# A change to a kernel

A Trainium2 kernel in Tile. Each change is traced through the code before it is run; then its result is given, and at the end why.

## The inputs

From the reference program:

~~~python
D_MODEL = 1024
BATCH = 1
SEQ = 1024
DEPTH = 2
GRID_W = 64
CTX_LEN = 256
EPS = 1e-6
GLA_HEADS = 4
GLA_DK = 32
GLA_DV = 64
GLA_K = GLA_HEADS * GLA_DK
GLA_V = GLA_HEADS * GLA_DV
GATE_RANK = 16
GATE_TEMP = 16.0
GLA_CHUNK = 64
DIFF_HEADS = 4
DIFF_DH = 64
DIFF_DV = 2 * DIFF_DH
DIFF_QK = DIFF_HEADS * 2 * DIFF_DH
DIFF_V = DIFF_HEADS * DIFF_DV
Q_BLOCK = 128
ROPE_BASE = 10000.0
AX_DIM = DIFF_DH // 2
POOL_WINDOWS = (2, 4, 8, 16)
POOL_CH = 64
POOL_W = len(POOL_WINDOWS) * POOL_CH
MIX_WIDTH = GLA_V + DIFF_V + POOL_W
IN_SIZES = (GLA_K, GLA_K, GLA_V, GLA_V, GATE_RANK, GATE_RANK, DIFF_QK, DIFF_QK, DIFF_V, POOL_W)
IN_COLS = GLA_K + GLA_K + GLA_V + GLA_V + GATE_RANK + GATE_RANK + DIFF_QK + DIFF_QK + DIFF_V + POOL_W
N_GROUPS = 4
EXPERTS_PER_GROUP = 4
N_EXPERTS = N_GROUPS * EXPERTS_PER_GROUP
TOP_K = 2
D_EXPERT = 512
MOE_BLOCK = 256
kernel_name = "hybrid_gla_diffattn_pool_hmoe_dit"
~~~

The reference program's inputs, by name, type and shape:

~~~text
x: float32 [1, 1024, 1024]
c: float32 [1, 1024]
ctx: float32 [1, 256, 1024]
c_ctx: float32 [1024]
w_mod: float32 [2, 1024, 6144]
b_mod: float32 [2, 6144]
norm1: float32 [2, 1024]
norm2: float32 [2, 1024]
w_in: float32 [2, 1024, 2592]
w_out: float32 [2, 1024, 1024]
gla_wa2_f: float32 [2, 16, 128]
gla_ba_f: float32 [2, 128]
gla_wa2_b: float32 [2, 16, 128]
gla_ba_b: float32 [2, 128]
gla_norm: float32 [2, 256]
lam_q1: float32 [2, 64]
lam_k1: float32 [2, 64]
lam_q2: float32 [2, 64]
lam_k2: float32 [2, 64]
diff_norm: float32 [2, 512]
pool_w: float32 [2, 4, 64, 64]
pool_scale: float32 [2, 256]
router_wg: float32 [2, 1024, 4]
router_bg: float32 [2, 4]
router_we: float32 [2, 1024, 16]
router_be: float32 [2, 16]
exp_w1: float32 [2, 16, 1024, 512]
exp_w3: float32 [2, 16, 1024, 512]
exp_w2: float32 [2, 16, 512, 1024]
final_norm: float32 [1024]
~~~

## The kernel

This version passes the check below. Parts that the changes do not touch are left out, as marked.

~~~python
import math
from contextlib import ExitStack
from itertools import chain
import concourse.bass as bass
import concourse.tile as tile
from concourse import mybir
from concourse._compat import with_exitstack
F32 = mybir.dt.float32
F32R = mybir.dt.float32r
BF16 = mybir.dt.bfloat16
I32 = mybir.dt.int32
U32 = mybir.dt.uint32
AF = mybir.ActivationFunctionType
OP = mybir.AluOpType
# ... lines 15 to 17 left out
P = 128
D = 1024
KD = D // P
NCTX = 256
NLAT = 1024
OUT = (P + NLAT, D)
NTOK = NCTX + NLAT
CT = NCTX // P
NTILE = NTOK // P
SCRATCH = 8192
DEPTH = 2
EPS = 1e-6
GH, GDK, GDV = 4, 32, 64
DH, DHD, DDV = 4, 64, 128
NG, EPG = 4, 4
NE = NG * EPG
DE = 512
NUNIT = 12
POOL_WINDOWS = (2, 4, 8, 16)
VGA = 304
N_TG = 14
G_QG, G_KG, G_OG, G_PL, G_KD, G_QD = 0, 1, 2, 4, 6, 10
C_ID, C_MF, C_MB, C_UF, C_UB, C_LT, C_BO = 0, 128, 256, 384, 514, 644, 772
# ... lines 41 to 48 left out
def backbone_kernel(ctx: ExitStack, tc: tile.TileContext, x, ctx_in, cond, w_mod, b_mod, norm1, norm2, w_in_t, w_in_vg,
# ... lines 50 to 53 left out
    def split(hi, lo, src, eng=None):
        nc.scalar.activation(out=hi, in_=src, func=AF.Copy)
        (eng or nc.vector).tensor_tensor(out=lo, in0=src, in1=hi.bitcast(F32), op=OP.subtract)
    def mm3(o, lh, ll, rh, rl, start, stop):
        nc.tensor.matmul(o, lhsT=lh, rhs=rh, start=start, stop=False)
        nc.tensor.matmul(o, lhsT=lh, rhs=rl, start=False, stop=False)
        nc.tensor.matmul(o, lhsT=ll, rhs=rh, start=False, stop=stop)
# ... lines 61 to 75 left out
        for _ in range(3):
# ... lines 77 to 92 left out
    dram = ctx.enter_context(tc.tile_pool(name="dram", bufs=1, space=DRAM))
    cs = cpool.tile([P, C_END], F32, name="cs")
    ident = cs[:, C_ID:C_ID + P]
# ... lines 96 to 117 left out
    h2s = dram.tile([NTOK, D], F32, name="h2s")
# ... lines 119 to 126 left out
    NB = 3
    for l in range(depth):
        last = l == DEPTH - 1
        lam_init = 0.8 - 0.6 * math.exp(-0.3 * l)
        t0 = CT if last else 0
        tiles = list(range(t0, NTILE))
        cap = NTOK if not last else NLAT
        ns = NE * cap
        lst = ctx.enter_context(ExitStack())
        lp = lst.enter_context(tc.tile_pool(name=f"lp{l}", bufs=1))
        slots = dram.tile([ns, 3], F32, name=f"slots{l}")
        if l > 0:
            nc.scalar.dma_start(out=slots, in_=slot0[0:ns, :])
        cnt_i = lp.tile([P, NE], I32, name="cnt_i")
        ix = lp.tile([P, NB * NE], I32, name="ix")
        sw = lp.tile([P, NB * NE], F32, name="sw")
        yx = lp.tile([P, NB * NE], I32, name="yx")
# ... lines 144 to 146 left out
        sva = lp.tile([P, NTILE, 2, 4], F32, name="sva")
        di = lp.tile([P, NTILE, 2], I32, name="di")
# ... lines 149 to 151 left out
        gp = gst.enter_context(tc.tile_pool(name=f"gla_in{l}", bufs=1, side="right", reuse_waits="tile"))
# ... lines 153 to 159 left out
        with ExitStack() as st:
            st.enter_context(tc.manual_schedule())
            hp = st.enter_context(tc.tile_pool(name=f"hT{l}", bufs=1, side="right", reuse_waits="tile"))
            hh, hl, xf, zf = {}, {}, {}, {}
            wp = st.enter_context(tc.tile_pool(name=f"wr{l}", bufs=2, reuse_waits="tile"))
# ... lines 165 to 170 left out
                    raw = wp.tile([P, 4 * VGA], F32, name="raw", tag="raw", bufs=3)
# ... lines 172 to 194 left out
            with ExitStack() as st1:
                sp = st1.enter_context(tc.tile_pool(name=f"s1{l}", bufs=2, reuse_waits="tile"))
                vp = st1.enter_context(tc.tile_pool(name=f"v1{l}", bufs=1, reuse_waits="tile"))
                pb = st1.enter_context(tc.tile_pool(name=f"pb{l}", bufs=1, space=PSUM))
# ... lines 199 to 255 left out
                        sq = sp.tile([P, D], BF16, name="sq", tag="stg")
# ... lines 257 to 266 left out
                        tp = pb.tile([P, 2, 256], F32, name="tp", tag="tp", bufs=3)
# ... lines 268 to 272 left out
                            hf = sp.tile([P, 4, 256], F32, name="hf", tag="hf", bufs=2)
# ... lines 274 to 369 left out
                for p_, ci in enumerate(order):
                    off = ci * 256
                    nx = order[p_ + 1] if p_ + 1 < len(order) else None
# ... lines 373 to 414 left out
                seq = [("og", 0), ("vd", 0), ("og", 1), ("vd", 1)]
# ... lines 416 to 451 left out
            gw = st.enter_context(tc.tile_pool(name=f"gw{l}", bufs=2, reuse_waits="tile"))
            gs_ = st.enter_context(tc.tile_pool(name=f"gs{l}", bufs=1, reuse_waits="tile"))
# ... lines 454 to 490 left out
            def gla_decay(i):
# ... lines 492 to 502 left out
                for d, t in enumerate(slot_t[i]):
# ... lines 504 to 511 left out
                    if outs(i)[d]:
                        for h in range(GH):
                            hs = slice(32 * h, 32 * h + 32)
# ... lines 515 to 569 left out
            R = {}
            def hn1(off, n):
                m = n // P
                sq = gsq
# ... lines 574 to 609 left out
            def gla_general():
                nq = [0]
                for d in range(2):
# ... lines 613 to 615 left out
                    for i, t in enumerate((fw, bw)[d]):
# ... lines 617 to 624 left out
                        def wide_q(e_):
                            q_ = qe[nq[0] % 2][0]
                            nq[0] += 1
                            for h in range(GH):
                                hs = slice(32 * h, 32 * h + 32)
                                nc.vector.tensor_tensor(out=q_[hs, h, :], in0=qT[hs, ts_], in1=e_[hs, :], op=OP.mult)
                            return q_
                        if not (last and t < CT):
                            at = gw.tile([P, GH, P], F32, name="gat", tag="am0", bufs=1)
# ... lines 634 to 702 left out
            def ev_rope(dst, sc):
                def f(ps, off, n):
# ... lines 705 to 708 left out
                    if n > m:
                        o = off + m - NCTX
                        cos, sin = rp[:, 0, o:o + n - m], rp[:, 1, o:o + n - m]
                        sw = gw.tile([P, 512], F32, name="sw", tag="sw", bufs=1)[:, 0:n - m]
                        pv, sv = ps[:, m:n], s[:, m:n]
# ... lines 714 to 722 left out
            seq = []
# ... lines 724 to 727 left out
            nb = sum(NLAT if s[2] else NTOK for s in seq)
# ... lines 729 to 784 left out
        with ExitStack() as st:
            ap_ = ast.enter_context(tc.tile_pool(name=f"at{l}", bufs=1, reuse_waits="tile"))
            wk = ast.enter_context(tc.tile_pool(name=f"aw{l}", bufs=2, reuse_waits="tile"))
            pS = pst.enter_context(tc.tile_pool(name=f"pS{l}", bufs=1, space=PSUM, reuse_waits="tile"))
# ... lines 789 to 795 left out
            def pool_ops():
# ... lines 797 to 813 left out
                def edges(i):
                    for so, do, n in seqs:
                        for e in range(2):
                            x0 = so + e * (n - 8)
# ... lines 818 to 866 left out
            def expo(u, m):
# ... lines 868 to 871 left out
                acc = s1a[:, h, t:t + 1] if m == 0 else u["sm"][:, 0:1]
# ... lines 873 to 881 left out
            def transp(u, j0):
# ... lines 883 to 888 left out
                tp = pS.tile([P, 512], F32, name="atp", tag="atp", bufs=1)[:, 0:nn * P]
# ... lines 890 to 892 left out
            def evac(u, j0):
                if ("tp", j0) in u:
                    tp = u["tp", j0]
# ... lines 896 to 901 left out
            def norm_ops(h, oh, part=None):
# ... lines 903 to 907 left out
                lo = NSPL if part == 1 else t0
                hi = NSPL if part == 0 else NTILE
                sl, cl = slice(lo * P, hi * P), slice(lo - t0, hi - t0)
# ... lines 911 to 935 left out
                ds = [lambda off=off, n=n: d(off, n) for off, n in cks]
# ... lines 937 to 952 left out
                    wks[k] = wop.tile([P, 2, NTOK], F32R, name="wk" + nm, tag=nm)[:, :, 0:D]
# ... lines 954 to 966 left out
            NSPL = t0 if last else 4
# ... lines 968 to 1002 left out
            units = []
# ... lines 1004 to 1007 left out
            for i in range(len(order) + 3):
# ... lines 1009 to 1018 left out
                p1, p2, p3 = [units[i - j] if j <= i < len(order) + j else None for j in (1, 2, 3)]
# ... lines 1020 to 1085 left out
            wk = st.enter_context(tc.tile_pool(name=f"ow{l}", bufs=2, reuse_waits="tile"))
# ... lines 1087 to 1129 left out
            T = {}
            def tl(nm, shape, n, dt=F32):
                bufs = 3 if nm in ("eg", "wt", "rbs", "rm", "hot", "eb", "ep", "rj", "ei") else 2 if nm in ("rr", "rw") else 1
                if not n:
                    return wk.tile([P] + shape, dt, name=nm, tag=nm, bufs=bufs)
                return wk.tile([P, 3] + shape[1:], dt, name=nm, tag=nm, bufs=bufs)[:, 0:n]
            def bcx(v, shape):
                return v.to_broadcast([P] + shape)
            def route_a(ts):
# ... lines 1139 to 1145 left out
                ei = tl("ei", [n, 8], n, U32)
# ... lines 1147 to 1189 left out
            def route_mm(ts):
                n, hot, eb, ep, eg, wt, ei = T[ts[0]]
# ... lines 1192 to 1195 left out
            def route_b(ts):
                n, hot, eb, ep, eg, wt, ei, rp_ = T[ts[0]]
                a, b = ts[0], ts[0] + n
                sv = sva[:, a:b]
# ... lines 1200 to 1204 left out
                gs = tl("gs", [n, 1], n)
# ... lines 1206 to 1232 left out
            def route_t(ts, j, eng):
                n, hot, bs, rm = [T[ts[0]][q] for q in (0, 1, 8, 9)]
                t = ts[j]
                R = tl("rr", [2, P], 0)
# ... lines 1237 to 1246 left out
            def route_s(t):
                R, rhs = T["t", t]
                for z in range(2):
                    nc.tensor.matmul(slp, lhsT=R[:, z, :], rhs=rhs[:, z], start=(t == tiles[0] and z == 0), stop=(t == tiles[-1] and z == 1))
            def route_c(ts):
                ei, r_ = [T[ts[0]][q] for q in (6, 10)]
# ... lines 1253 to 1266 left out
            def evac_ops(i, n, yp):
                c = 1 if tiles[i] < CT else 0
                ns_ = slice(n * 512, (n + 1) * 512)
# ... lines 1270 to 1272 left out
                tm, xt, ss = tms[i], xts[i], sss[i]
                nc.vector.tensor_tensor(out=tm[:, ns_], in0=yp, in1=bc["g1", c][:, ns_], op=OP.mult)
                yield
                nc.vector.tensor_tensor(out=xt[:, ns_], in0=xt[:, ns_], in1=tm[:, ns_], op=OP.add)
                sq = wk.tile([P, 512], BF16, name="sq3", tag="sq3")
                nc.scalar.activation(out=sq, in_=xt[:, ns_], func=AF.Square, accum_out=ss[:, n:n + 1])
                yield
                nc.vector.tensor_tensor(out=tm[:, ns_], in0=xt[:, ns_], in1=bc["sc2", c][:, ns_], op=OP.mult)
# ... lines 1281 to 1285 left out
            def fin_ops(i):
                ss = sss[i]
                nc.gpsimd.dma_start(out=xb[(tiles[i] + 1) * P:(tiles[i] + 2) * P, :], in_=xts[i])
                nc.vector.scalar_tensor_tensor(out=ss[:, 0:1], in0=ss[:, 1:2], scalar=1.0 / D, in1=ss[:, 0:1], op0=OP.mult, op1=OP.add)
                y, t = [wk.tile([P, 1], F32, name=nm, tag=nm) for nm in ("r3y", "r3t")]
# ... lines 1291 to 1295 left out
            def h2_out(i):
                c = 1 if tiles[i] < CT else 0
                nc.scalar.activation(out=tms[i], in_=tms[i], func=AF.Copy, scale=sss[i])
                nc.gpsimd.tensor_tensor(out=tms[i], in0=tms[i], in1=bc["sh2", c], op=OP.add)
                nc.gpsimd.dma_start(out=h2s[tiles[i] * P:(tiles[i] + 1) * P, :], in_=tms[i])
            hts = {}
            def turn2(i, j):
                if j == 0:
                    hts[i] = wk.tile([P, KD, P], F32, name="h2T", tag="h2T")
                tp = tpt[j]
                for q in range(4):
                    k = 4 * j + q
                    nc.tensor.transpose(tp[:, q, :], tms[i][:, k * P:(k + 1) * P], ident)
                nc.scalar.activation(out=hts[i][:, 4 * j:4 * j + 4, :], in_=tp, func=AF.Copy)
            def logits(i):
                c = 1 if tiles[i] < CT else 0
                for k in range(KD):
                    nc.tensor.matmul(small[:, 0:20], lhsT=hts[i][:, k, :], rhs=wrt[:, k, :], start=(k == 0), stop=(k == KD - 1))
                nc.vector.scalar_tensor_tensor(out=lg[:, tiles[i], 0:20], in0=small[:, 0:20], scalar=sss[i], in1=cbr[:, c, :],
                                               op0=OP.mult, op1=OP.add)
            def mix_in(i):
                if i >= nt:
                    return
                mh = wk.tile([P, KD, P], F32R, name="mh", tag="mh")
                ml = wk.tile([P, KD, P], F32R, name="ml", tag="ml")
                r0 = tiles[i] * P
                nc.scalar.activation(out=mh, in_=mix[:, :, r0:r0 + P], func=AF.Copy)
                nc.gpsimd.tensor_tensor(out=ml, in0=mix[:, :, r0:r0 + P], in1=mh.bitcast(F32), op=OP.subtract)
                m0[i] = (mh, ml)
            def proj(i, n, ks):
                mh, ml = m0[i]
                for k in ks:
                    mm3(ypt[2 * (i % 2) + n], mh[:, k, :], ml[:, k, :], wks[k][:, 0, n * 512:(n + 1) * 512],
# ... lines 1329 to 1339 left out
            batches = {j[-1]: tiles[j[0]:j[-1] + 1] for j in ([(0, 1), (2, 3), (4, 5), (6, 6), (7, 7)] if last else [(0, 1), (2, 3), (4, 5), (6, 7), (8, 8), (9, 9)])}
            pend = []
            def slot():
                if pend:
                    pend.pop(0)()
            for i in range(1, nt + 1):
# ... lines 1346 to 1352 left out
                if i == 1:
                    for c in ((0,) if last else (1, 0)):
# ... lines 1355 to 1370 left out
                if i < nt:
# ... lines 1372 to 1375 left out
                    if B:
                        route_mm(B)
                        weave(chain(evac_ops(i, 1, ypt[2 * (i % 2) + 1]), fin_ops(i)), route_b(B))
                        pend += route_steps(B, 3, nc.vector if B[-1] == tiles[-2] else nc.gpsimd)
# ... lines 1380 to 1389 left out
            nc.tensor.matmul(small[:, 32:48], lhsT=onesb, rhs=eacc)
            pd = tl("pd", [NB * NE], 0)
            nc.vector.tensor_scalar(out=pd, in0=slp[:, 0, :], scalar1=lane, scalar2=None, op0=OP.mult)
            for o, q in ((ix, 1), (yx, 2)):
                nc.vector.scalar_tensor_tensor(out=o, in0=slp[:, q, :], scalar=lane, in1=pd, op0=OP.add, op1=OP.subtract)
            nc.vector.tensor_copy(out=cnt_i, in_=small[:, 32:48])
            nc.vector.tensor_copy(out=sw, in_=slp[:, 3, :])
            ends[1]()
        mst.close()
        if "cnt" in dbg and l == 0:
            nc.sync.dma_start(out=dbg["cnt"], in_=cnt_i)
            nc.sync.dma_start(out=dbg["xb"], in_=xb[P:])
            nc.sync.dma_start(out=dbg["h2"], in_=h2s)
        with ExitStack() as st:
# ... lines 1404 to 1580 stand in the diff
                oxl = mp1.tile([P, 2], I32, name="ox")
                lane, ox = oxl[:, 0:1], oxl[:, 1:2]
# ... lines 1583 to 1591 stand in the diff
                    nc.vector.tensor_scalar(out=ss, in0=ss, scalar1=1.0 / D, scalar2=EPS, op0=OP.mult, op1=OP.add)
                    yield
                    yield from rsqrt_ops(y, t, ss)
                def out_op(j):
# ... lines 1596 to 1620 stand in the diff
                    nc.vector.scalar_tensor_tensor(out=yt, in0=y, scalar=w, in1=g2b[0], op0=OP.mult, op1=OP.mult)
                    some(g)
                    nc.vector.tensor_tensor(out=X[8], in0=X[8], in1=yt, op=OP.add)
                    some(g)
                    out_op(1)
                    weave(g)
                    for j in (8, 5, 6, 7):
                        sq_ops(j)
                    g = inv_ops(4, 9)
                    for j in (2, 3):
                        out_op(j)
                        some(g, 6)
                    weave(g)
                    nc.scalar.activation(out=X[7], in_=X[7], func=AF.Copy, scale=fs[:, 1, 7:8])
                    nc.gpsimd.tensor_tensor(out=X[7], in0=X[7], in1=fn, op=OP.mult)
# ... lines 1636 to 1712 stand in the diff
        if f"xf{l}" in dbg:
            nc.sync.dma_start(out=dbg[f"xf{l}"], in_=xb[P:])
_ORDER = ["x", "ctx_in", "cond", "w_mod", "b_mod", "norm1", "norm2", "w_in_t", "w_in_vg", "w_in_vd", "w_out", "wa2",
          "gla_norm", "lam_v", "diff_norm", "pool_w", "pool_scale", "router_w", "router_b", "experts", "final_norm",
          "consts", "rope", "slot0", "levels", "edges"]
def layout(i):
    import numpy as np
    i = {k: np.asarray(v) for k, v in i.items()}
    ca = np.ascontiguousarray
    a = {}
    a["x"] = ca(i["x"].reshape(NLAT, D))
    a["ctx_in"] = ca(i["ctx"].reshape(NCTX, D))
    a["cond"] = ca(np.stack([i["c"].reshape(D), i["c_ctx"].reshape(D)]).reshape(2, KD, P).transpose(2, 1, 0))
# ... lines 1726 to 1732 left out
    tg = np.concatenate([qg, kg, og, pl, kd, qd], axis=-1)
    a["w_in_t"] = ca(tg.reshape(DEPTH, KD, P, N_TG, P).transpose(0, 3, 2, 1, 4))
    z = np.zeros(af.shape, af.dtype)
    a["w_in_vg"] = ca(np.concatenate([vg, af, z, ab], axis=-1).transpose(0, 2, 1, 3))
# ... lines 1737 to 1743 left out
    a["lam_v"] = ca(np.stack([i["lam_q1"], i["lam_k1"], i["lam_q2"], i["lam_k2"]], axis=1).reshape(DEPTH, 4 * DHD))
    a["diff_norm"] = ca(i["diff_norm"].reshape(DEPTH, DH, P).transpose(0, 2, 1))
    pw = np.zeros((DEPTH, P, 2, P), np.float32)
    for g in range(4):
        s = slice(64 * (g % 2), 64 * (g % 2) + 64)
# ... lines 1749 to 1751 left out
    a["router_w"] = ca(np.concatenate([i["router_we"], i["router_wg"]], axis=-1).reshape(DEPTH, KD, P, 20).transpose(0, 2, 1, 3))
    a["router_b"] = ca(np.concatenate([i["router_be"], i["router_bg"]], axis=-1))
    ex = np.empty((DEPTH, NE, NUNIT, P, D), np.float32)
# ... lines 1755 to 1758 left out
    a["experts"] = ex
# ... lines 1760 to 1762 left out
def constants():
# ... lines 1764 to 1769 left out
    lo = (r < 64).astype(np.float32)
    c[:, C_UF:C_UF + P] = ((r[:, None] <= r[None, :]).astype(np.float32) - lo[:, None]) / 16.0
    c[:, C_UF + 128] = lo / 16.0
    c[:, C_UB:C_UB + P] = ((r[:, None] >= r[None, :]).astype(np.float32) - (1 - lo)[:, None]) / 16.0
    c[:, C_UB + 128] = (1 - lo) / 16.0
# ... lines 1775 to 1787 left out
    for g, w in enumerate(POOL_WINDOWS):
        ps = slice(64 * (g % 2), 64 * (g % 2) + 64)
        c[ps, C_IW + g // 2] = 1.0 / w
        for q, n in enumerate((NCTX, NLAT)):
# ... lines 1792 to 1818 left out
def kernel(**inputs):
# ... lines 1820 to 1827 left out
    for name in _ORDER:
        arrays[f"in_{name}_dram"] = given[name]
        args.append(nc.dram_tensor(f"in_{name}_dram", given[name].shape, _mybir.dt.from_np(given[name].dtype),
                                   kind="ExternalInput").ap())
    args.append(nc.dram_tensor("out_0_dram", OUT, _mybir.dt.float32, kind="ExternalOutput").ap())
# ... lines 1833 to 1836 left out
~~~

## The check

Each version is built for the chip and then run in the instruction-level simulator with its race detector on. The run must end, and the outputs must be finite and agree with the reference within bounds. A version can fail by a data race, a semaphore race, a deadlock, NaN or inf, wrong values, a read of memory that it has not written, or a refusal by the build. The simulator fills memory that was never written with NaN and refuses most reads of bytes that still belong to an earlier tile. Tile gives a tile its slot at its first write; tiles of one tag take their slots in the order in which the code first writes them, while other ready work may be reordered; a deadlock over slots is found when the kernel is built.

## Change 1, to the kernel above

~~~diff
--- before.py
+++ after.py
@@ -1404,177 +1404,189 @@
             wk = st.enter_context(tc.tile_pool(name=f"mw{l}", bufs=2, reuse_waits="tile"))
             mp1 = st.enter_context(tc.tile_pool(name=f"m1{l}", bufs=1, reuse_waits="tile"))
             pm_ = st.enter_context(tc.tile_pool(name=f"pm{l}", bufs=1, space=PSUM))
-            RAW = 8
-            YT = 3
-            early = True
-            xg2 = mp1.tile([P, D], F32, name="xg2")
+            RAW, NEW, YT, R = 8, 12, 3, P // 2
+            eo = [EPG * g + i for i in range(EPG) for g in (0, 2, 1, 3)]
+            flat = [(e, u) for e in eo for u in range(NUNIT)]
+            raw_t = [mp1.tile([P, D], F32, name=f"eraw{i}") for i in range(RAW)]
+            ew_t = [mp1.tile([P, 2, D], F32R, name=f"ew{i}") for i in range(NEW)]
+            xg_t = [mp1.tile([P, D], F32, name=f"xg{i}") for i in range(3)]
+            x0_t = [mp1.tile([P, KD, 2 * P], F32R, name=f"x0{i}") for i in range(2)]
+            xe_t = [None] + [mp1.tile([P, KD, 2 * P], F32R, name=f"xe{i}") for i in (1, 2)]
             g2b = {}
             for c in ((0,) if last else (0, 1)):
                 g2b[c] = mp1.tile([P, D], F32, name=f"g2{c}")
             swc = sw if last else mp1.tile([P, NB * NE], F32, name="swc")
-            eo = [EPG * g + i for i in range(EPG) for g in (0, 2, 1, 3)]
-            seq = [(e, u) for e in eo for u in range(NUNIT)]
-            raws = []
-            def fetch():
-                if seq:
-                    e, u = seq.pop(0)
-                    raw = wk.tile([P, D], F32, name="eraw", tag="eraw", bufs=RAW)
-                    nc.sync.dma_start(out=raw, in_=experts[l, e, u])
-                    raws.append(raw)
-            def load_unit(u, more=True, eng=None):
-                raw = raws.pop(0)
-                w = wk.tile([P, 2, D], F32R, name="ew", tag="ew", bufs=13)
+            acc = [pm_.tile([P, 2, 512], F32, name=f"acc{i}") for i in range(3)]
+            def fetch(i):
+                if i < len(flat):
+                    nc.sync.dma_start(out=raw_t[i % RAW], in_=experts[l, flat[i][0], flat[i][1]])
+            def load_unit(i, more=True, eng=None):
+                if i >= len(flat):
+                    return
+                raw, w = raw_t[i % RAW], ew_t[i % NEW]
                 nc.scalar.activation(out=w[:, 0, :], in_=raw, func=AF.Copy)
-                eng = eng or (nc.gpsimd if u % 3 == 2 else nc.vector)
+                eng = eng or (nc.gpsimd if i % 3 == 2 else nc.vector)
                 eng.tensor_tensor(out=w[:, 1, :], in0=raw, in1=w[:, 0, :].bitcast(F32), op=OP.subtract)
                 if more:
-                    fetch()
-                return w
+                    fetch(i + RAW)
             st.enter_context(tc.manual_schedule())
-            for _ in range(RAW):
-                fetch()
-            def gather(idx, tag):
-                g = wk.tile([P, D], F32, name="xg", tag=tag, bufs=YT if tag == "yt" else 1)
+            for i in range(RAW):
+                fetch(i)
+            def col(e, b):
+                return slice(b * NE + e, b * NE + e + 1)
+            def gather_to(g, idx):
                 nc.gpsimd.indirect_dma_start(out=g, out_offset=None, in_=h2s,
                                              in_offset=bass.IndirectOffsetOnAxis(ap=idx, axis=0))
-                return g
-            gg = [None, None]
-            for b in (1, 0):
-                gg[b] = gather(ix[:, eo[0] + b * NE:eo[0] + b * NE + 1], f"xg{b}")
-            units = [load_unit(u, False, nc.gpsimd if u in (3, 6) else nc.vector) for u in range(7)]
-            for _ in range(7):
-                fetch()
-            xt_ = [[mp1.tile([P, KD, n], F32R, name=f"x{n}{i}") for n in (P + P // 2, P)] for i in range(3)]
-            def prep(g, xt):
-                xh, xl = xt[0][:, :, P // 2:], xt[1]
-                def half(j, tag="xtp"):
-                    tp = pm_.tile([P, 4, P], F32, name="xtp", tag=tag, bufs=1 if tag == "xtp" else 2)
-                    for i in range(4):
-                        nc.tensor.transpose(tp[:, i, :], g[:, (4 * j + i) * P:(4 * j + i + 1) * P], ident)
-                    split(xh[:, 4 * j:4 * j + 4, :], xl[:, 4 * j:4 * j + 4, :], tp)
-                    nc.vector.tensor_copy(out=xt[0][:, 4 * j:4 * j + 4, 0:P // 2], in_=xl[:, 4 * j:4 * j + 4, 0:P // 2].bitcast(F32))
-                return half
+            def gather(ei, b):
+                if ei < NE:
+                    gather_to(xg_t[b], ix[:, col(eo[ei], b)])
+            for b in range(3):
+                gather(0, b)
+            for i in range(7):
+                load_unit(i, False, nc.gpsimd if i in (3, 6) else nc.vector)
+            for i in range(7):
+                fetch(RAW + i)
+            def turn_x(g, xt, j, n=P):
+                tp = pm_.tile([P, 4, P], F32, name="xtp", tag="xtp", bufs=1)[:, :, 0:n]
+                for i in range(4):
+                    nc.tensor.transpose(tp[:, i, :], g[0:n, (4 * j + i) * P:(4 * j + i + 1) * P], ident[0:n, 0:n])
+                split(xt[:, 4 * j:4 * j + 4, 0:n], xt[:, 4 * j:4 * j + 4, n:2 * n], tp)
             def gain(n, w, wc):
                 yt = wk.tile([P, D], F32, name="yt", tag="yt", bufs=YT)
                 if not last:
                     nc.scalar.activation(out=yt[0:n], in_=g2b[1][0:n], func=AF.Copy, scale=wc[0:n])
                     nc.vector.scalar_tensor_tensor(out=yt[0:n], in0=g2b[0][0:n], scalar=w[0:n], in1=yt[0:n], op0=OP.mult, op1=OP.add)
                 return yt
-            def scatter(yt, y, n, w, yidx):
+            def weigh(o, y, yt, n, w, sl):
                 if last:
-                    nc.vector.scalar_tensor_tensor(out=yt[0:n], in0=y[0:n], scalar=w[0:n], in1=g2b[0][0:n], op0=OP.mult, op1=OP.mult)
+                    nc.vector.scalar_tensor_tensor(out=o, in0=y, scalar=w[0:n], in1=g2b[0][0:n, sl], op0=OP.mult, op1=OP.mult)
                 else:
-                    nc.vector.tensor_tensor(out=yt[0:n], in0=y[0:n], in1=yt[0:n], op=OP.mult)
+                    nc.vector.tensor_tensor(out=o, in0=y, in1=yt[0:n, sl], op=OP.mult)
+            def send(yt, n, yidx):
                 nc.gpsimd.indirect_dma_start(out=xb, out_offset=bass.IndirectOffsetOnAxis(ap=yidx[0:n], axis=0),
                                              in_=yt[0:n], in_offset=None, compute_op=OP.add)
-            def block(xt, units, wl_, wc_, yidx, side, s, end=None):
-                xh, xl = xt[0][:, :, P // 2:], xt[1]
-                gts = []
-                def gtr(g, hf):
-                    tp = pm_.tile([P, 2, P], F32, name="gtp", tag="gt", bufs=1)
+            class Block:
+                def __init__(self, p, nb, full, xt, base, w, wc, yidx):
+                    self.p, self.full, self.xt, self.base = p, full, xt, base
+                    self.w, self.wc, self.yidx = w, wc, yidx
+                    if nb <= 2:
+                        self.h = [acc[0][:, p, :], acc[1][:, p, :]]
+                        self.y = acc[2 if p == 0 else 1]
+                    else:
+                        self.h = [acc[p // 2][:, p % 2, :], acc[(p + 3) // 2][:, (p + 3) % 2, :]]
+                        self.y = acc[p]
+                    self.g, self.gt = {}, {}
+                def unit(self, u):
+                    return ew_t[(self.base + u) % NEW]
+                def pair(self, o, hi, lo, both, wh, wl, start, stop):
+                    if self.full:
+                        mm3(o, hi, lo, wh, wl, start, stop)
+                        return
+                    if not stop:
+                        nc.tensor.matmul(o, lhsT=both, rhs=wh, start=start, stop=False)
+                    nc.tensor.matmul(o[0:R], lhsT=hi, rhs=wl, start=False, stop=False)
+                    if stop:
+                        nc.tensor.matmul(o, lhsT=both, rhs=wh, start=start, stop=True)
+                def mm(self, u):
+                    w = self.unit(u)
+                    n = P if self.full else R
+                    if u < 8:
+                        for i in range(2):
+                            k = 2 * (u % 4) + i
+                            cs_ = slice(i * 512, (i + 1) * 512)
+                            self.pair(self.h[u // 4], self.xt[:, k, 0:n], self.xt[:, k, n:2 * n], self.xt[:, k, 0:2 * n],
+                                      w[:, 0, cs_], w[:, 1, cs_], k == 0, k == KD - 1)
+                    else:
+                        f = u - 8
+                        gt = self.gt[f // 2]
+                        for i in range(2):
+                            cs_ = slice(i * 512, (i + 1) * 512)
+                            self.pair(self.y[:, i, :], gt[:, f % 2, 0:n], gt[:, f % 2, n:2 * n], gt[:, f % 2, 0:2 * n],
+                                      w[:, 0, cs_], w[:, 1, cs_], f == 0, f == 3)
+                def act(self, hf):
+                    h = self.h[hf]
+                    g = wk.tile([P, 256], F32, name="g", tag=f"g{self.p}", bufs=1)
+                    if self.full:
+                        nc.scalar.activation(out=g, in_=h[:, 0:256], func=AF.Silu)
+                        nc.vector.tensor_tensor(out=g, in0=g, in1=h[:, 256:512], op=OP.mult)
+                    else:
+                        s = wk.tile([P, 512], F32, name="hs", tag="hs", bufs=1)[0:R]
+                        g = g[0:R]
+                        nc.scalar.activation(out=s, in_=h[R:], func=AF.Copy)
+                        nc.vector.tensor_tensor(out=s, in0=h[0:R], in1=s, op=OP.add)
+                        nc.scalar.activation(out=g, in_=s[:, 0:256], func=AF.Silu)
+                        nc.vector.tensor_tensor(out=g, in0=g, in1=s[:, 256:512], op=OP.mult)
+                    self.g[hf] = g
+                def turn_g(self, hf):
+                    n = P if self.full else R
+                    g = self.g[hf]
+                    tp = pm_.tile([P, 2, P], F32, name="gtp", tag="gt", bufs=1)[:, :, 0:n]
                     for i in range(2):
-                        nc.tensor.transpose(tp[:, i, :], g[:, i * P:(i + 1) * P], ident)
-                    ghl = wk.tile([P, 2, 2, P], F32R, name="ghl", tag=f"ghl{hf}{s}", bufs=1)
-                    gh, gl = ghl[:, 0], ghl[:, 1]
-                    split(gh, gl, tp)
-                    gts.append((gh, gl))
-                gs = []
-                for hf in range(2):
-                    hps = pm_.tile([P, 4, P], F32, name="hps", tag="hps" + s, bufs=2).rearrange("p a b -> p (a b)")
-                    for u in range(4):
-                        w = units[4 * hf + u]
+                        nc.tensor.transpose(tp[:, i, :], g[:, i * P:(i + 1) * P], ident[0:n, 0:n])
+                    gt = wk.tile([P, 2, 2 * P], F32R, name="ghl", tag=f"ghl{hf}{self.p}", bufs=1)
+                    split(gt[:, :, 0:n], gt[:, :, n:2 * n], tp)
+                    self.gt[hf] = gt
+                def gain(self):
+                    self.yt = gain(P if self.full else R, self.w, self.wc)
+                def out(self):
+                    yt = self.yt
+                    if self.full:
+                        weigh(yt, self.y.rearrange("p a b -> p (a b)"), yt, P, self.w, slice(0, D))
+                        send(yt, P, self.yidx)
+                    else:
                         for i in range(2):
-                            k = 2 * u + i
-                            mm3(hps, xh[:, k, :], xl[:, k, :], w[:, 0, i * 512:(i + 1) * 512], w[:, 1, i * 512:(i + 1) * 512],
-                                k == 0, k == KD - 1)
+                            sl = slice(i * 512, (i + 1) * 512)
+                            s = wk.tile([P, 512], F32, name="hs", tag="hs", bufs=1)[0:R]
+                            nc.scalar.activation(out=s, in_=self.y[R:, i, :], func=AF.Copy)
+                            nc.vector.tensor_tensor(out=s, in0=self.y[0:R, i, :], in1=s, op=OP.add)
+                            weigh(yt[0:R, sl], s, yt, R, self.w, sl)
+                        send(yt, R, self.yidx)
+            def run(blocks, before, after):
+                nb = len(blocks)
+                for s in range(NUNIT + nb - 1):
+                    for b in blocks:
+                        u = s - b.p
+                        if not 0 <= u < NUNIT:
+                            continue
+                        if b.p == 0:
+                            before(s, 0)
+                        b.mm(u)
+                        if b.p == 0:
+                            before(s, 1)
                         if u == 3:
-                            g = wk.tile([P, 256], F32, name="g", tag=f"g{s}2", bufs=1)
-                            nc.scalar.activation(out=g, in_=hps[:, 0:256], func=AF.Silu)
-                            nc.vector.tensor_tensor(out=g, in0=g, in1=hps[:, 256:512], op=OP.mult)
-                            gs.append(g)
-                        if hf == 1 and u == 1:
-                            gtr(gs[0], 0)
-                        side(4 * hf + u)
-                yps = pm_.tile([P, 2, 512], F32, name="yps", tag="yps", bufs=1)
-                for f in range(4):
-                    w = units[8 + f]
-                    for n in range(2):
-                        gh, gl = gts[f // 2]
-                        mm3(yps[:, n, :], gh[:, f % 2, :], gl[:, f % 2, :], w[:, 0, n * 512:(n + 1) * 512],
-                            w[:, 1, n * 512:(n + 1) * 512], f == 0, f == 3)
-                        if (f, n) == (0, 1):
-                            gtr(gs[1], 1)
-                        if (f, n) == (2, 0):
-                            yt = gain(P, wl_, wc_)
-                        if (f, n) == (0, 1):
-                            side(8)
-                    if f in (1, 2):
-                        side(8 + f)
-                (end or scatter)(yt, yps.rearrange("p a b -> p (a b)"), P, wl_, yidx)
-                side(11)
-            def block_half(xt, units, wl_, wc_, yidx):
-                R = P // 2
-                xw = xt[0]
-                gx = wk.tile([P, 4, 2, R], F32R, name="gx", tag="ghl0e", bufs=1)
-                s = wk.tile([P, D], F32, name="s", tag="yt", bufs=YT)
-                gs = []
-                def pass2(o, l2, lh, wh, wl, start, stop):
-                    if not stop:
-                        nc.tensor.matmul(o, lhsT=l2, rhs=wh, start=start, stop=False)
-                    nc.tensor.matmul(o[0:R], lhsT=lh, rhs=wl, start=False, stop=False)
-                    if stop:
-                        nc.tensor.matmul(o, lhsT=l2, rhs=wh, start=start, stop=True)
-                def gtr(g, f, n):
-                    tp = pm_.tile([P, 2, R], F32, name="gtp", tag="gt", bufs=1)
-                    for i in range(n):
-                        nc.tensor.transpose(tp[:, i, :], g[:, i * P:(i + 1) * P], ident[0:R, 0:R])
-                    split(gx[:, f:f + n, 1, :], gx[:, f:f + n, 0, :], tp[:, 0:n, :])
-                for hf, q0, n in ((0, 0, 2), (1, 0, 1), (1, 1, 1)):
-                    w_ = n * P
-                    hps = pm_.tile([P, 2, w_], F32, name="hps", tag="hpse", bufs=2)
-                    for k in range(KD):
-                        wu = units[4 * hf + k // 2][:, :, (k % 2) * 512:(k % 2 + 1) * 512].rearrange("p a (w q) -> p a w q", w=2)
-                        wu = wu[:, :, :, q0 * P:q0 * P + w_]
-                        pass2(hps, xw[:, k, 0:P], xw[:, k, R:P], wu[:, 0], wu[:, 1], k == 0, k == KD - 1)
-                        if q0 == 1 and k in (3, 7):
-                            gtr(*gs[k // 4])
-                    g = wk.tile([P, w_], F32, name="g", tag=f"ge{n}", bufs=1 if n == 2 else 2)[0:R, :]
-                    sv = s[0:R, hf * 512 + q0 * 256:hf * 512 + q0 * 256 + 2 * w_].rearrange("p (w q) -> p w q", w=2)
-                    nc.scalar.activation(out=sv, in_=hps[R:], func=AF.Copy)
-                    nc.vector.tensor_tensor(out=sv, in0=hps[0:R], in1=sv, op=OP.add)
-                    nc.scalar.activation(out=g, in_=sv[:, 0], func=AF.Silu)
-                    nc.vector.tensor_tensor(out=g, in0=g, in1=sv[:, 1], op=OP.mult)
-                    gs.append((g, 2 * hf + q0, n))
-                yps = pm_.tile([P, 2, 512], F32, name="yps", tag="yps", bufs=1)
-                for f in range(4):
-                    for n in range(2):
-                        ns_ = slice(n * 512, (n + 1) * 512)
-                        w = units[8 + f]
-                        pass2(yps[:, n, :], gx[:, f, :, :], gx[:, f, 1, :], w[:, 0, ns_], w[:, 1, ns_], f == 0, f == 3)
-                        if f == 2 and n == 0:
-                            gtr(*gs[2])
-                yt = gain(R, wl_, wc_)
-                for n in range(2):
-                    ns_ = slice(n * 512, (n + 1) * 512)
-                    nc.scalar.activation(out=s[0:R, ns_], in_=yps[R:, n, :], func=AF.Copy)
-                    nc.vector.tensor_tensor(out=s[0:R, ns_], in0=yps[0:R, n, :], in1=s[0:R, ns_], op=OP.add)
-                scatter(yt, s, R, wl_, yidx)
-            def col(e, b):
-                return slice(b * NE + e, b * NE + e + 1)
-            def idle(u):
+                            b.act(0)
+                        elif u == 5:
+                            b.turn_g(0)
+                        elif u == 7:
+                            b.act(1)
+                        elif u == 8:
+                            b.turn_g(1)
+                        elif u == 10:
+                            b.gain()
+                        elif u == 11:
+                            b.out()
+                        if b.p == 0:
+                            before(s, 2)
+                    after(s)
+                after(NUNIT + nb - 1)
+            def nothing(*a):
                 pass
-            for b in (1, 0):
-                pf = prep(gg[b], xt_[2 * b])
-                pf(0, ("hps", "xtp")[b])
-                pf(1, ("hpse", "hpse")[b])
-            units += [load_unit(u) for u in range(7, NUNIT)]
+            def blocks_of(ei, kinds, b0=0):
+                e, nb = eo[ei], len(kinds)
+                return [Block(p, nb, k == "f", x0_t[ei % 2] if p + b0 == 0 else xe_t[p + b0], ei * NUNIT,
+                              sw[:, col(e, p + b0)], None if last else swc[:, col(e, p + b0)], yx[:, col(e, p + b0)])
+                        for p, k in enumerate(kinds)]
+            for j in range(2):
+                turn_x(xg_t[0], x0_t[0], j)
+            gather(1, 0)
+            for i in range(7, NEW):
+                load_unit(i)
             for c in g2b:
                 nc.sync.dma_start(out=g2b[c], in_=modd[l, c:c + 1, 5 * D:6 * D].to_broadcast([P, D]))
             if not last:
                 nc.vector.tensor_scalar(out=swc, in0=ix, scalar1=NCTX, scalar2=None, op0=OP.is_lt)
                 nc.vector.tensor_tensor(out=swc, in0=swc, in1=sw, op=OP.mult)
                 nc.vector.tensor_tensor(out=sw, in0=sw, in1=swc, op=OP.subtract)
-            final = []
             if last:
                 fn = mp1.tile([P, D], F32, name="fn")
                 nc.sync.dma_start(out=fn, in_=final_norm.to_broadcast([P, D]))
@@ -1583,9 +1595,9 @@
                 fs = mp1.tile([P, 3, 10], F32, name="fs")
                 nc.gpsimd.iota(lane, pattern=[[0, 1]], base=0, channel_multiplier=1)
                 nc.vector.scalar_tensor_tensor(out=ox, in0=yx[:, col(eo[-1], 0)], scalar=-NCTX, in1=lane, op0=OP.add, op1=OP.max)
-                X = {}
+                X = raw_t + [xg_t[0]]
                 def sq_ops(j):
-                    sq = wk.tile([P, D], BF16, name="sq4", tag="ew", bufs=13)
+                    sq = wk.tile([P, D], BF16, name="sq4", tag="hs", bufs=1)
                     nc.scalar.activation(out=sq, in_=X[j], func=AF.Square, accum_out=fs[:, 0, j:j + 1])
                 def inv_ops(a, b):
                     ss, y, t = [fs[:, q, a:b] for q in range(3)]
@@ -1596,25 +1608,24 @@
                     nc.vector.scalar_tensor_tensor(out=X[j], in0=X[j], scalar=fs[:, 1, j:j + 1], in1=fn, op0=OP.mult, op1=OP.mult)
                     if j < len(tiles):
                         nc.sync.dma_start(out=out[P + j * P:2 * P + j * P, :], in_=X[j])
-                def ending(u):
-                    if u == 0:
-                        X[8] = wk.tile([P, D], F32, name="xg", tag="xg0", bufs=1)
+                def ending(s):
+                    if s == 0:
                         nc.gpsimd.indirect_dma_start(out=X[8], out_offset=None, in_=xb,
                                                      in_offset=bass.IndirectOffsetOnAxis(ap=yx[:, col(eo[-1], 0)], axis=0))
                         for j, t in enumerate(tiles):
-                            X[j] = wk.tile([P, D], F32, name="xt4", tag="eraw", bufs=RAW)
                             nc.sync.dma_start(out=X[j], in_=xb[P + t * P:2 * P + t * P, :])
-                    if u == 9:
+                    if s == 9:
                         sq_ops(0)
                         sq_ops(1)
-                    if u == 10:
+                    if s == 10:
                         sq_ops(2)
                         weave(inv_ops(0, 2))
                         out_op(0)
                 def some(g, n=4):
                     for _ in range(n):
                         next(g, None)
-                def fix(yt, y, n, w, yidx):
+                def fix(blk):
+                    yt, y, w = blk.yt, blk.y.rearrange("p a b -> p (a b)"), blk.w
                     sq_ops(3)
                     sq_ops(4)
                     g = inv_ops(2, 4)
@@ -1636,77 +1647,83 @@
                     for j in (4, 5, 6, 8):
                         out_op(j)
                     nc.sync.dma_start(out=out[P + 7 * P:2 * P + 7 * P, :], in_=X[7])
+            def overflow(ei):
+                e = eo[ei]
+                with tc.If(cnt > 3 * P):
+                    for t in tiles:
+                        for j in range(2):
+                            nc.gpsimd.indirect_dma_start(
+                                out=slots, out_offset=bass.IndirectOffsetOnAxis(ap=di[:, t, j:j + 1], axis=0),
+                                in_=sva[:, t, j, 1:4], in_offset=None)
+                    with tc.For_i(e * cap + 3 * P, e * cap + cnt, P) as i:
+                        sd = wk.tile([P, 3], F32, name="sd", tag="sd", bufs=1)
+                        nc.sync.dma_start(out=sd, in_=slots[bass.ds(i, P), :])
+                        si = wk.tile([P, 2], I32, name="si", tag="si", bufs=1)
+                        nc.vector.tensor_copy(out=si, in_=sd[:, 0:2])
+                        g = wk.tile([P, D], F32, name="xo", tag="yt", bufs=YT)
+                        gather_to(g, si[:, 0:1])
+                        for j in range(2):
+                            turn_x(g, xe_t[1], j)
+                        if not last:
+                            nc.vector.tensor_scalar(out=sd[:, 0:1], in0=sd[:, 0:1], scalar1=float(NCTX), scalar2=None, op0=OP.is_lt)
+                            nc.vector.tensor_tensor(out=sd[:, 1:2], in0=sd[:, 0:1], in1=sd[:, 2:3], op=OP.mult)
+                            nc.vector.tensor_tensor(out=sd[:, 2:3], in0=sd[:, 2:3], in1=sd[:, 1:2], op=OP.subtract)
+                        run([Block(0, 1, True, xe_t[1], ei * NUNIT, sd[:, 2:3], sd[:, 1:2], si[:, 1:2])], nothing, nothing)
+            def arm(ei, kinds):
+                if len(kinds) > 2 and kinds[2] == "f":
+                    overflow(ei)
+                blocks = blocks_of(ei, kinds)
+                nb = len(blocks)
+                def before(s, q):
+                    b = s + 1
+                    if b < 3 and q == 0 and b < nb:
+                        turn_x(xg_t[b], xe_t[b], 0, P if blocks[b].full else R)
+                    if b < 3 and q == 1:
+                        if b < nb:
+                            turn_x(xg_t[b], xe_t[b], 1, P if blocks[b].full else R)
+                        gather(ei + 1, b)
+                    if ei + 1 < NE and q == 2 and s in (8, 9):
+                        turn_x(xg_t[0], x0_t[(ei + 1) % 2], s - 8)
+                        if s == 9:
+                            gather(ei + 2, 0)
+                def after(s):
+                    if 0 <= s - nb < NUNIT:
+                        load_unit(ei * NUNIT + s - nb + NEW)
+                run(blocks, before, after)
+            def extra(ei, kinds):
+                if kinds[-1] == "f" and len(kinds) == 2:
+                    overflow(ei)
+                blocks = blocks_of(ei, kinds, 1)
+                for b in blocks:
+                    for j in range(2):
+                        turn_x(xg_t[b.p + 1], xe_t[b.p + 1], j, P if b.full else R)
+                run(blocks, nothing, nothing)
             cnt = nc.values_load(cnt_i[0:1, eo[0]:eo[0] + 1], min_val=0, max_val=cap)
-            gg[0] = gather(ix[:, col(eo[1], 0)], "xg0")
-            gg[1] = gather(ix[:, col(eo[1], 1)], "xg1")
-            if early:
-                nc.gpsimd.indirect_dma_start(out=xg2, out_offset=None, in_=h2s,
-                                             in_offset=bass.IndirectOffsetOnAxis(ap=ix[:, col(eo[0], 2)], axis=0))
             for ei, e in enumerate(eo):
-                x0, x1, x2 = xt_[ei % 2], xt_[2], xt_[(ei + 1) % 2]
-                with tc.If(cnt > P + P // 2) as big:
-                    if not early:
-                        nc.gpsimd.indirect_dma_start(out=xg2, out_offset=None, in_=h2s,
-                                                     in_offset=bass.IndirectOffsetOnAxis(ap=ix[:, col(e, 2)], axis=0))
-                    p2 = prep(xg2, x2)
-                    def side1(u):
-                        if u in (10, 11):
-                            p2(u - 10, ("xtp", "hpse")[u - 10])
-                    block(x1, units, sw[:, col(e, 1)], swc[:, col(e, 1)], yx[:, col(e, 1)], side1, "e")
-                    with tc.If(cnt > 2 * P + P // 2) as big2:
-                        block(x2, units, sw[:, col(e, 2)], swc[:, col(e, 2)], yx[:, col(e, 2)], idle, "e")
-                        with tc.If(cnt > 3 * P):
-                            for t in tiles:
-                                for j in range(2):
-                                    nc.gpsimd.indirect_dma_start(
-                                        out=slots, out_offset=bass.IndirectOffsetOnAxis(ap=di[:, t, j:j + 1], axis=0),
-                                        in_=sva[:, t, j, 1:4], in_offset=None)
-                            with tc.For_i(e * cap + 3 * P, e * cap + cnt, P) as i:
-                                sd = wk.tile([P, 3], F32, name="sd", tag="sd", bufs=1)
-                                nc.sync.dma_start(out=sd, in_=slots[bass.ds(i, P), :])
-                                si = wk.tile([P, 2], I32, name="si", tag="si", bufs=1)
-                                nc.vector.tensor_copy(out=si, in_=sd[:, 0:2])
-                                p3 = prep(gather(si[:, 0:1], "yt"), x1)
-                                p3(0)
-                                p3(1)
-                                if not last:
-                                    nc.vector.tensor_scalar(out=sd[:, 0:1], in0=sd[:, 0:1], scalar1=float(NCTX), scalar2=None, op0=OP.is_lt)
-                                    nc.vector.tensor_tensor(out=sd[:, 1:2], in0=sd[:, 0:1], in1=sd[:, 2:3], op=OP.mult)
-                                    nc.vector.tensor_tensor(out=sd[:, 2:3], in0=sd[:, 2:3], in1=sd[:, 1:2], op=OP.subtract)
-                                block(x1, units, sd[:, 2:3], sd[:, 1:2], si[:, 1:2], idle, "e")
-                    with big2.Else():
-                        with tc.If(cnt > 2 * P):
-                            block_half(x2, units, sw[:, col(e, 2)], swc[:, col(e, 2)], yx[:, col(e, 2)])
-                with big.Else():
-                    with tc.If(cnt > P):
-                        block_half(x1, units, sw[:, col(e, 1)], swc[:, col(e, 1)], yx[:, col(e, 1)])
-                nxt = []
-                nx = {}
-                def side(u):
-                    if ei + 1 == NE:
-                        return
+                if ei + 1 < NE:
                     f = eo[ei + 1]
-                    for _ in range((0, 1, 1, 1, 1, 1, 1, 1, 1, 1, 1, 2)[u] if ei == 0 else (1, 1, 1, 1, 1, 1, 0, 1, 1, 1, 1, 2)[u]):
-                        nxt.append(load_unit(len(nxt)))
-                    if early and u == 1:
-                        nc.gpsimd.indirect_dma_start(out=xg2, out_offset=None, in_=h2s,
-                                                     in_offset=bass.IndirectOffsetOnAxis(ap=ix[:, col(f, 2)], axis=0))
-                    if u == 0:
-                        nx["c"] = nc.values_load(cnt_i[0:1, f:f + 1], min_val=0, max_val=cap)
-                    at = (6, 7, 9, 10) if ei == 0 else (4, 5, 8, 9)
-                    if u in at:
-                        j, q = divmod(at.index(u), 2)
-                        if q == 0:
-                            nx["p"] = prep(gg[j], (x2, x1)[j])
-                        nx["p"](q, ("xtp", "hpse")[q])
-                        if q and ei + 2 < NE:
-                            gg[j] = gather(ix[:, col(eo[ei + 2], j)], f"xg{j}")
-                if last and ei + 1 == NE:
-                    block(x0, units, sw[:, col(e, 0)], None, yx[:, col(e, 0)], ending, "", fix)
-                    break
-                block(x0, units, sw[:, col(e, 0)], swc[:, col(e, 0)], yx[:, col(e, 0)], side, "")
+                    nxc = nc.values_load(cnt_i[0:1, f:f + 1], min_val=0, max_val=cap)
+                fin_ = last and ei + 1 == NE
+                with tc.If(cnt > P + R) as c1:
+                    with tc.If(cnt > 2 * P) as c2:
+                        with tc.If(cnt > 2 * P + R) as c3:
+                            extra(ei, "ff") if fin_ else arm(ei, "fff")
+                        with c3.Else():
+                            extra(ei, "fh") if fin_ else arm(ei, "ffh")
+                    with c2.Else():
+                        extra(ei, "f") if fin_ else arm(ei, "ff")
+                with c1.Else():
+                    with tc.If(cnt > P) as c4:
+                        extra(ei, "h") if fin_ else arm(ei, "fh")
+                    if not fin_:
+                        with c4.Else():
+                            arm(ei, "f")
+                if fin_:
+                    blk = blocks_of(ei, "f")
+                    blk[0].out = lambda: fix(blk[0])
+                    run(blk, nothing, ending)
                 if ei + 1 < NE:
-                    units, cnt = nxt, nx["c"]
+                    cnt = nxc
             if last:
                 nc.gpsimd.indirect_dma_start(out=out, out_offset=bass.IndirectOffsetOnAxis(ap=ox, axis=0), in_=X[8], in_offset=None)
         lst.close()
~~~

### Trace

1. The diff in order.
 - Constants: `RAW, NEW, YT, R = 8, 12, 3, P // 2`. Fixed tiles `raw_t` (8), `ew_t` (12), `xg_t` (3), `x0_t` (2) and `xe_t` (2) replace the tags eraw, ew, xg0, xg1 and the `xt_` tiles.
 - PSUM: three two-bank `acc` tiles replace hps, hpse and yps; xtp and gt stay.
 - `fetch`/`load_unit` take an absolute index i.
 - `turn_x`, `weigh`, `send`, class `Block` and `run` replace `prep`, `scatter`, `block` and `block_half`.
 - Ending: `X = raw_t + [xg_t[0]]`, sq4 moves to tag "hs", and `fix(blk)` takes a block.
 - `overflow`, `arm`, `extra`, and a tree of `tc.If` with five arms. Weight loads and next gathers now sit inside the arms.

2. SBUF bytes per partition, layer 0.
 - Old: eraw 32768, ew 13*8192 = 106496, xg 12288, `xt_` 3*(6144+4096) = 30720, yt 12288, g2 8192, ghl 4*2048 = 8192, g2/ge2/ge1 3072. Total 214016.
 - New: raw 32768, ew 98304, xg 12288, x0 and xe 32768, yt 12288, g2 8192, ghl 6*2048 = 12288, g0..g2 3072, hs 2048. Total 214016.
 - The totals are equal and swc, sd, si are unchanged. In the last layer `fn` stands for g21, and fewer ghl and g tags are used. No growth.

3. PSUM: acc 3*2 banks + xtp 1 + gt 1 = 8. This fits exactly, as the old 2+2+1+1+2 did.

4. Do default tags make the list tiles share one slot? `g2b[c] = mp1.tile([P, D], F32, name=f"g2{c}")` keeps two tiles live in a bufs=1 pool in the passing code, so different names are different tags. The new names eraw0.., ew0.., xg0.., x00, x01, xe1, xe2 and acc0.. are all different within their pools.

5. Weight ring.
 - Prologue: fetch 0..7, load 0..6 without refill, fetch 8..14 into raw 0..6. Load 7 reads raw 7 and fetches 15 into raw 7; loads 8..11 read raw 0..3 and fetch 16..19 there. Units 0..11 are then in `ew_t`.
 - In an arm, `after(s)` loads `ei*12 + s - nb + 12`. First, s = nb: i = 12 reads raw 4 (fetch 12), writes ew 0 and fetches 20 into raw 4.
 - The last reader of ew u is block nb-1 at s = u+nb-1, which precedes the load at s = u+nb. The last load, slot 11, comes from the extra `after(NUNIT + nb - 1)`.
 - Every arm (f, fh, ff, ffh, fff) therefore loads exactly 12. At ei = 14 the loads reach 191; after that `if i >= len(flat): return` and `if i < len(flat)` stop both. Closed.

6. Banks, nb = 3.
 - Block 0: h = acc0[0], acc1[1]; y = acc0. Block 1: h = acc0[1], acc2[0]; y = acc1. Block 2: h = acc1[0], acc2[1]; y = acc2.
 - Does y start over a live h? Block 0's y starts at s=8; acc0[1] was last read by block 1's act(0) at s=4.
 - Block 1's y starts at s=9; acc1[0] was read at s=5 and acc1[1] at s=7.
 - Block 2's y starts at s=10; acc2[0] was read at s=8 and acc2[1] at s=9, by `b.act(1)` after u=7. All are dead.

7. Banks, nb = 2. Block 1's y = acc1 starts at s=9. acc1[0] (block 0's h[1]) was read at s=7 and acc1[1] at s=8. Block 0's y = acc2 is alone. Concurrent groups always sit in different banks, so no start clears another group's written-bits; the Trainium skill's PSUM page puts the zero region at one bank times the quadrants written.

8. Half block. `both = xt[:, k, 0:2 * n]` with n = 64 holds hi in columns 0..63 and lo in 64..127.
 - `turn_x(..., R)` writes exactly those: `xt[..., 0:n]` and `xt[..., n:2 * n]`. At k=0 the 128-partition matmul starts, then `o[0:R]` adds hi*wl. At k=7 `o[0:R]` comes first and the full one ends.
 - `act` copies h[R:] to s and adds h[0:R], giving hi*wh + hi*wl + lo*wh, the mm3 sum. The add has one PSUM input. `turn_g` passes a 64-row g with `ident[0:n, 0:n]`, output [128, 64]. Legal shapes.

9. Is gt read before it is written? mm at u=8,9 reads gt[0], written at u=5; u=10,11 reads gt[1], written after mm(8) by `b.turn_g(1)`. Tag g{p} (one slot): act(0) at u=3, transposed at u=5, act(1) at u=7. In half blocks `s` is written and consumed inside one call, so tag hs never waits for a later instruction. yt: gains at s=10,11,12 and outs at 11,12,13 stay within three slots. No slot cycle.

10. x operands.
 - ei=0: x0_t[0] comes from gather(0,0), then gather(1,0). At s=8,9 `turn_x(xg_t[0], x0_t[1], s - 8)`, then gather(2,0).
 - Extra rows: s=0, q=0 and 1 fill xe_t[1] around block 0's mm(0); block 1 reads it at s=1. s=1 fills xe_t[2]; block 2 starts at s=2. `gather(ei + 1, b)` follows the reading turn even when b >= nb, so every arm refills xg_t[1] and xg_t[2]. At ei=14 gather(16,0) is skipped, which leaves xg_t[0] free for X[8].

11. Count tree: >192 and >256 and >320 gives fff; 257..320 ffh; 193..256 ff; 129..192 fh; else f. Each covers its rows. `overflow` runs for "fff", and for "ff" in `extra`, under `cnt > 3 * P`. Its block uses xe_t[1] before the arm rewrites it, and needs all 12 units, which step 5 gives at arm entry. `nxc` is loaded before the tree, so cnt and nxc are both live; register limits are not in the printed lines.

12. Last expert, last layer. `extra` sends blocks 1 and 2 to xb, then block 0 runs with `ending`. raw_t is idle, since no fetch is left. `ending(0)` loads X from xb after those sends. `blk[0].out = lambda: fix(blk[0])` is an instance attribute, so `b.out()` calls it at s=11. `gain` made yt unwritten there; `fix` writes yt before reading. sq4 is 2048 bytes, the size of hs. wc is None only where `last`, and `gain` reads wc only when not last.

13. Names. Inside `Block.gain`, `gain(...)` finds the outer function, since class scope does not enclose methods. `R` is rebound from the dict to 64; layer 1 rebinds `R = {}` before `hn1` is defined, and route_t has its own R. Nothing printed breaks.

14. Tiles crossing arms. x0_t[1], xe_t and acc get their first write inside an If arm and are used in sibling arms. In the passing code `xt_[1]` was first written in `big` and later written outside, so a slot granted in an arm survives there. New is that DMAs on sync (`fetch`) and gathers are issued in an arm and consumed in the next tree. Tile derives those waits from recorded accesses; scatters already left arms in flight. How waits merge over five arms cannot be read off these lines, and stays the residual risk.

15. Weighing: no step found a fault. The space sum is identical, banks are disjoint in time, and ring indices match at the first trip, every nb and the end. The riskiest new access is the read of `raw_t`/`xg_t` filled by a DMA in a previous arm; every arm issues the same fills (step 5, `after(NUNIT + nb - 1)`, and step 10). The forecast is a pass.

Verdict before the run: it passes the check (chance of passing: 71 in 100).

### Result

The version passed the check. It also gave the right result on a Trainium2 chip.

## Why change 1 passed

A near version was refused by the build:

~~~text
ValueError: Not enough space for pool "m10" with 188.1875 kb per partition, max_allocated=0 in MemoryType.SB. There was 180.21875 kb per partition left
  Pool allocated at kernel.py:1405
  line 1851, in kernel: backbone_kernel(tc, *args)
~~~

From that version to this one:

~~~diff
--- before.py
+++ after.py
@@ -1405,5 +1405,5 @@
             mp1 = st.enter_context(tc.tile_pool(name=f"m1{l}", bufs=1, reuse_waits="tile"))
             pm_ = st.enter_context(tc.tile_pool(name=f"pm{l}", bufs=1, space=PSUM))
-            RAW, NEW, YT, R = 8, 13, 3, P // 2
+            RAW, NEW, YT, R = 8, 12, 3, P // 2
             eo = [EPG * g + i for i in range(EPG) for g in (0, 2, 1, 3)]
             flat = [(e, u) for e in eo for u in range(NUNIT)]
@@ -1598,5 +1598,5 @@
                 X = raw_t + [xg_t[0]]
                 def sq_ops(j):
-                    sq = wk.tile([P, D], BF16, name="sq4", tag="sq4", bufs=1)
+                    sq = wk.tile([P, D], BF16, name="sq4", tag="hs", bufs=1)
                     nc.scalar.activation(out=sq, in_=X[j], func=AF.Square, accum_out=fs[:, 0, j:j + 1])
                 def inv_ops(a, b):
~~~

The tightest place is SBUF space, by the builder's rule, stated in the message, that a pool must fit in what is left per partition. In layer 0 `mp1` holds `raw_t` 32768 bytes, `ew_t` 12 * 8192 = 98304, `xg_t` 12288, `x0_t` and `xe_t` 32768, two g2 tiles 8192 and `swc` 192. That is 184512 bytes, or 180.1875 kb. The near version had `NEW` at 13, one more 8192-byte tile, hence the message's 188.1875 kb against 180.21875 kb left. `RAW, NEW, YT, R = 8, 12, 3, P // 2` fits with 32 bytes to spare. The other differing line, sq4 moved to tag "hs", is in the last layer's code, so the refusal of "m10" does not test it.

Twelve slots also have to be enough for the data. `after(s)` loads unit `ei * NUNIT + s - nb + NEW` one step after the last block reads the same slot, and the extra `after(NUNIT + nb - 1)` fills slot 11. Every arm therefore leaves twelve units for the next expert. The PSUM tiles take 6 + 1 + 1 = 8 banks, and each `y` reuses an h bank only after `act` has read it. These orders come from the code.

The trace in hindsight. The forecast was right. Step 2 decided the space question: both of its sums recount to 214016 bytes, and the passing kernel had fitted. Step 5 closes the ring of twelve and steps 6 and 7 the banks. Step 2 is false where it says that in the last layer "fewer ghl and g tags are used": `extra(ei, "ff") if fin_ else arm(ei, "fff")` gives experts 0 to 14 three blocks there too, so six ghl tags and three g tags. The total does not grow for it. Step 14 left open how waits merge over the arms, and step 11 the register limit, both without printed lines. The pass settles the register limit, and the pass and the chip run settle the waits for the counts that were run; the arms that those counts did not take are not run.

To carry over. When rotating tags become fixed tiles, add up the pool in bytes per partition against the space left, since one 8192-byte weight tile decided it here, and then check that the smaller ring is refilled only after its last reader in every arm.
